# A change to a kernel

A Trainium2 kernel in Tile. Each change is traced through the code before it is run; then its result is given, and at the end why.

## The inputs

From the reference program:

~~~python
D_MODEL = 1024
BATCH = 1
SEQ = 512
DEPTH = 2
DEC_BATCH = 1
DEC_SEQ = 256
PAST_LEN = 128
ATT_HEADS = 4
ATT_QK_DIM = 64
ATT_V_DIM = 128
ATT_WIDTH = ATT_HEADS * ATT_V_DIM
LSTM_HEADS = 4
LSTM_QK_DIM = 64
LSTM_V_DIM = 128
LSTM_WIDTH = LSTM_HEADS * LSTM_V_DIM
MIX_WIDTH = ATT_WIDTH + LSTM_WIDTH
N_GATES = 4 * LSTM_HEADS
COL_WIDTHS = (ATT_HEADS * 2 * ATT_QK_DIM,
              ATT_HEADS * 2 * ATT_QK_DIM,
              ATT_WIDTH,
              LSTM_HEADS * LSTM_QK_DIM,
              LSTM_HEADS * LSTM_QK_DIM,
              LSTM_WIDTH,
              LSTM_WIDTH,
              N_GATES)
IN_WIDTH = 512 + 512 + 512 + 256 + 256 + 512 + 512 + 16
V_COLS = ((1024, 1536), (2048, 2560))
D_FF = 2816
CONV_WIDTH = 3
Q_BLOCK = 128
CHUNK = 128
ALPHA = (2 * DEPTH) ** 0.25
BETA = (8 * DEPTH) ** -0.25
EPS = 1e-5
kernel_name = "hybrid_diffattn_mlstm_encoder"
_drawn_inputs = setup_inputs
def setup_inputs(seed: int = 0) -> dict:
    key = jax.random.key(seed)
    ks = jax.random.split(key, 20)
    f32 = jnp.float32
    nrm = lambda k, shape: jax.random.normal(k, shape, f32)
    col = jnp.arange(IN_WIDTH)
    v_mask = ((col >= V_COLS[0][0]) & (col < V_COLS[0][1])) | ((col >= V_COLS[1][0]) & (col < V_COLS[1][1]))
    col_scale = jnp.where(v_mask, BETA, 1.0).astype(f32)
    w_in = nrm(ks[2], (DEPTH, D_MODEL, IN_WIDTH)) * (D_MODEL ** -0.5) * col_scale
    f_off = jnp.linspace(3.0, 6.0, LSTM_HEADS, dtype=f32)
    zero_h = jnp.zeros((LSTM_HEADS,), f32)
    gate_off = jnp.concatenate([zero_h, f_off, zero_h, f_off])
    gate_bias = gate_off + 0.1 * nrm(ks[3], (DEPTH, N_GATES))
    return {
        "x_prompt": nrm(ks[0], (BATCH, SEQ, D_MODEL)),
        "x_sample": nrm(ks[1], (DEC_BATCH, DEC_SEQ, D_MODEL)),
        "w_in": w_in,
        "gate_bias": gate_bias,
        "lam_q1": 0.1 * nrm(ks[4], (DEPTH, ATT_QK_DIM)),
        "lam_k1": 0.1 * nrm(ks[5], (DEPTH, ATT_QK_DIM)),
        "lam_q2": 0.1 * nrm(ks[6], (DEPTH, ATT_QK_DIM)),
        "lam_k2": 0.1 * nrm(ks[7], (DEPTH, ATT_QK_DIM)),
        "att_norm_g": 1.0 + 0.02 * nrm(ks[8], (DEPTH, ATT_WIDTH)),
        "lstm_norm_g": 1.0 + 0.02 * nrm(ks[9], (DEPTH, LSTM_WIDTH)),
        "w_out": nrm(ks[10], (DEPTH, MIX_WIDTH, D_MODEL)) * (MIX_WIDTH ** -0.5) * BETA,
        "ln1_g": 1.0 + 0.02 * nrm(ks[11], (DEPTH, D_MODEL)),
        "ln1_b": 0.02 * nrm(ks[12], (DEPTH, D_MODEL)),
        "w_gu": nrm(ks[13], (DEPTH, D_MODEL, 2 * D_FF)) * (D_MODEL ** -0.5) * BETA,
        "conv_w": nrm(ks[14], (DEPTH, CONV_WIDTH, D_FF)) * (CONV_WIDTH ** -0.5),
        "conv_b": 0.02 * nrm(ks[15], (DEPTH, D_FF)),
        "w_down": nrm(ks[16], (DEPTH, D_FF, D_MODEL)) * (D_FF ** -0.5) * BETA,
        "ln2_g": 1.0 + 0.02 * nrm(ks[17], (DEPTH, D_MODEL)),
        "ln2_b": 0.02 * nrm(ks[18], (DEPTH, D_MODEL)),
    }
def setup_inputs(seed=0):
    import zlib
    import numpy as np
    out = dict(_drawn_inputs(seed))
    spreads = {}
    factors = {'lam_q1': 4.501,
     'lam_q2': 2.992,
     'lam_k2': 2.793,
     'att_norm_g': 8.0,
     'lstm_norm_g': 8.0,
     'conv_b': 8.0}
    for name, (base, spread) in spreads.items():
        noise = np.random.default_rng([zlib.crc32(name.encode()), seed]).standard_normal(out[name].shape)
        drawn = base * np.exp(spread * noise) if base else spread * noise
        out[name] = __import__('jax').numpy.asarray(drawn.astype(out[name].dtype))
    for name, factor in factors.items():
        out[name] = (out[name] * factor).astype(out[name].dtype)
    return out
~~~

## The kernel

This version passes the check below.

~~~python
import math
from contextlib import ExitStack
import numpy as np
import concourse.bacc as bacc
import concourse.bass as bass
import concourse.tile as tile
from concourse import mybir
from concourse.bass_utils import run_bass_kernel_spmd
from concourse.masks import make_identity
F32 = mybir.dt.float32
F32R = mybir.dt.float32r
AF = mybir.ActivationFunctionType
ALU = mybir.AluOpType
PSUM = bass.MemoryType.PSUM
DEPTH = 2
SA, SB = 512, 256
T = SA + SB
NT = T // 128
D = 1024
DFF = 2816
NFF = DFF // 128
ALPHA = (2 * DEPTH) ** 0.25
EPS = 1e-5
BIG = 1e30
SEQS = ((0, 2), (2, 6))
FF_GROUPS = ((0, 6), (6, 12), (12, 18), (18, 22))
RING = 8
NPAIR = 6
NRAW = 3
WCOL = 1056
LAG = 2
class Weights:
    def __init__(self, nc, raw_pool, hl_pool, items):
        self.nc, self.raw_pool, self.hl_pool, self.items = nc, raw_pool, hl_pool, items
        self.raw, self.hl = {}, {}
        self.n_dma = self.n_conv = self.n_got = self.n_done = 0
    def _dma(self, i):
        ap, n, _ = self.items[i]
        t = self.raw_pool.tile([128, WCOL], F32, tag="raw", name=f"raw{i}")
        self.nc.sync.dma_start(t[:, :n], ap)
        self.raw[i] = t
    def _conv(self, i):
        _, n, dst = self.items[i]
        while self.n_dma <= i:
            self._dma(self.n_dma)
            self.n_dma += 1
        r = self.raw.pop(i)
        if dst is None:
            h = self.hl_pool.tile([128, WCOL], F32R, tag="wh", name=f"wh{i}")[:, :n]
            l = self.hl_pool.tile([128, WCOL], F32R, tag="wl", name=f"wl{i}")[:, :n]
            src = r[:, :n]
            self.hl[i] = (h, l)
        else:
            h, l = dst
            src = r[:, :n].rearrange("p (k t) -> p k t", k=8)
        self.nc.scalar.activation(h, src, AF.Identity)
        self.nc.vector.tensor_tensor(out=l, in0=src, in1=h.bitcast(F32), op=ALU.subtract)
        while self.n_dma < min(len(self.items), i + 1 + NRAW):
            self._dma(self.n_dma)
            self.n_dma += 1
    def pump(self):
        live = sum(1 for j in range(self.n_done, self.n_conv) if self.items[j][2] is None)
        while self.n_conv < len(self.items):
            if self.items[self.n_conv][2] is None:
                if live >= NPAIR:
                    break
                live += 1
            self._conv(self.n_conv)
            self.n_conv += 1
    def get(self, a):
        while self.items[self.n_got][2] is not None:
            self.n_got += 1
        i = self.n_got
        self.n_got += 1
        h, l = self.hl[i]
        return i, h.rearrange("p (a b) -> p a b", a=a), l.rearrange("p (a b) -> p a b", a=a)
    def done(self, i):
        self.hl.pop(i)
        self.n_done = i + 1
        self.pump()
def trunk(ctx, nc, tc, d, o, depth=DEPTH):
    V, S, G, PE = nc.vector, nc.scalar, nc.gpsimd, nc.tensor
    X = mybir.AxisListType.X
    cp = ctx.enter_context(tc.tile_pool(name="const", bufs=1))
    wr = ctx.enter_context(tc.tile_pool(name="wraw", bufs=NRAW))
    wh = ctx.enter_context(tc.tile_pool(name="whl", bufs=NPAIR))
    sm = ctx.enter_context(tc.tile_pool(name="small", bufs=4))
    pp = ctx.enter_context(tc.tile_pool(name="psum", bufs=1, space=PSUM))
    banks = {"d": 3, "s": 2, "t": 1, "u": 1, "L": 1}
    def P(tag, name):
        return pp.tile([128, 512], F32, tag=tag, name=name, bufs=banks[tag])
    actA = cp.tile([128, 8, 2, T], F32R, name="actA")
    items = []
    def unit(ap, n=1024):
        items.append((ap, n, None))
    for t in range(NT):
        tok = slice(t * 128, (t + 1) * 128)
        items.append((d["xT"][t], 1024, (actA[:, :, 0, tok], actA[:, :, 1, tok])))
        if t == 0:
            for u in range(4):
                unit(d["w_c1"][0, u], 1056)
    for l in range(depth):
        if l:
            for u in range(4):
                unit(d["w_c1"][l, u], 1056)
        for u in range(4):
            unit(d["w_av"][l, u])
        for h in range(4):
            unit(d["w_aq"][l, h])
            unit(d["w_ak"][l, h])
            if h == 0:
                for u in range(4):
                    unit(d["w_lv"][l, u])
        for u in range(4):
            unit(d["w_lo"][l, u])
        for hf in range(2):
            for u in range(4):
                unit(d["w_out"][l, hf, u])
        seq = []
        for gi, (f0, f1) in enumerate(FF_GROUPS):
            for f in range(f0, f1):
                seq.append(("f", f))
                if f == f0 and gi:
                    seq.append(("g", gi - 1))
        seq.append(("g", len(FF_GROUPS) - 1))
        for kind, i in seq:
            if kind == "f":
                unit(d["w_g"][l, i])
                unit(d["w_u"][l, i])
            else:
                f0, f1 = FF_GROUPS[i]
                for hf in range(2):
                    for u in range(f0 // 2, f1 // 2):
                        unit(d["w_down"][l, hf, u])
    ffn_seq = seq
    W = Weights(nc, wr, wh, items)
    W.pump()
    ident = cp.tile([128, 128], F32, name="ident")
    make_identity(nc, ident)
    dneg = cp.tile([128, 896], F32, name="dneg")
    G.iota(dneg, [[-1, 896]], base=384, channel_multiplier=1, allow_small_or_imprecise_dtypes=True)
    V.scalar_tensor_tensor(out=dneg, in0=dneg, scalar=-1.0, in1=dneg, op0=ALU.mult, op1=ALU.min)
    tri = cp.tile([128, 2, 128], F32, name="tri")
    G.memset(tri, 0.0)
    for di, sg in ((0, 1), (1, -1)):
        G.affine_select(out=tri[:, di, :], in_=tri[:, di, :], pattern=[[sg, 128]], compare_op=ALU.is_ge, fill=BIG, base=0, channel_multiplier=-sg)
    rmask = cp.tile([128, 384], F32, name="rmask")
    G.memset(rmask, 1.0)
    G.memset(rmask[:, ::128], 0.0)
    sel = cp.tile([64, 4, 128], F32, name="sel")
    G.memset(sel, 0.0)
    for di in range(2):
        for pr in range(2):
            for hh in range(2):
                s = sel[:, di * 2 + pr, hh * 64:(hh + 1) * 64]
                G.affine_select(out=s, in_=s, pattern=[[0, 64]], compare_op=ALU.not_equal, fill=1.0, base=-(di * 32 + pr * 2 + hh), channel_multiplier=1)
    mhalf = cp.tile([128, 8], F32, name="mhalf")
    G.memset(mhalf, -0.5)
    gbias = cp.tile([128, DEPTH, 16], F32, name="gbias")
    nc.sync.dma_start(gbias, d["gate_bias"].partition_broadcast(128))
    attg = cp.tile([128, DEPTH, 4], F32, name="attg")
    nc.sync.dma_start(attg, d["attg"])
    convw = cp.tile([128, DEPTH, NFF, 4], F32, name="convw")
    nc.sync.dma_start(convw, d["conv"])
    nlam = cp.tile([128, DEPTH], F32, name="nlam")
    again = cp.tile([128, DEPTH, 4], F32, name="again")
    with tc.tile_pool(name="lam", bufs=1, reuse_waits="tile") as lm:
        lamv = lm.tile([128, DEPTH, 4, 64], F32, name="lamv")
        nc.sync.dma_start(lamv, d["lam"].partition_broadcast(128))
        lprod = lm.tile([128, DEPTH, 2, 64], F32, name="lprod")
        V.tensor_tensor(out=lprod, in0=lamv[:, :, 0::2, :], in1=lamv[:, :, 1::2, :], op=ALU.mult)
        lsum = sm.tile([128, DEPTH, 2], F32, tag="lsum", name="lsum", bufs=1)
        V.reduce_sum(lsum, lprod, axis=X)
    S.activation(lsum, lsum, AF.Exp)
    V.tensor_tensor(out=nlam, in0=lsum[:, :, 1], in1=lsum[:, :, 0], op=ALU.subtract)
    for l in range(DEPTH):
        li = 0.8 - 0.6 * math.exp(-0.3 * l)
        V.tensor_scalar(nlam[:, l:l + 1], nlam[:, l:l + 1], -li, 1.0, op0=ALU.add, op1=ALU.mult)
        V.tensor_scalar(again[:, l, :], attg[:, l, :], 1.0 - li, 0.0, op0=ALU.mult, op1=ALU.add)
    def xh(k, t, p):
        return actA[:, k, p, t * 128:(t + 1) * 128]
    PASSES = ((0, 0), (0, 1), (1, 0))
    def tok_major(t, units, ps, cols):
        n = 0
        for u, (_, h, l) in enumerate(units):
            for kk in range(2):
                for a, b in PASSES:
                    PE.matmul(ps, xh(u * 2 + kk, t, a), (h, l)[b][:, kk, cols], start=n == 0, stop=n == 23)
                    n += 1
    def feat_major(unit_, psA, psB):
        _, h, l = unit_
        n = 0
        for k in range(8):
            for a, b in ((0, 0), (0, 1), (1, 0)):
                w = (h, l)[a][:, k, :]
                PE.matmul(psB, w, actA[:, k, b, 0:SB], start=n == 0, stop=n == 23)
                PE.matmul(psA, w, actA[:, k, b, SB:T], start=n == 0, stop=n == 23)
                n += 1
    def transposed_split(src, name, tag, hi, lo):
        ps = P(tag, name)
        for i in range(4):
            PE.transpose(ps[:, i * 128:(i + 1) * 128], src[:, i * 128:(i + 1) * 128], ident)
        pv = ps.rearrange("p (a b) -> p a b", a=4)
        S.activation(hi, pv, AF.Identity)
        V.tensor_tensor(out=lo, in0=pv, in1=hi.bitcast(F32), op=ALU.subtract)
    for l in range(depth):
        RA = ExitStack()
        ra = RA.enter_context(tc.tile_pool(name=f"ra{l}", bufs=1, reuse_waits="tile", side="right"))
        hq = ra.tile([128, NT, 512], F32, name="hq")
        av = ra.tile([128, NT, 512], F32, name="av")
        sQ = ra.tile([128, 2, T], F32R, name="sQ")
        sK = ra.tile([128, 2, T], F32R, name="sK")
        kL = ra.tile([128, T], F32R, name="kL")
        LP = ExitStack()
        lp = LP.enter_context(tc.tile_pool(name=f"lp{l}", bufs=1, reuse_waits="tile"))
        vaug = lp.tile([128, NT, 4, 129], F32, name="vaug")
        gt = lp.tile([128, NT, 2, 2, 4], F32, name="gt")
        cols = lp.tile([128, NT, 4, 8], F32, name="cols")
        aB = lp.tile([128, 2, 2, 6], F32, name="aB")
        ssq = lp.tile([128, NT, 4], F32, name="ssq")
        rsl = lp.tile([128, NT, 4], F32, name="rsl")
        cst = {}
        lstmg = lp.tile([128, 512], F32, name="lstmg")
        nc.sync.dma_start(lstmg, d["lstmg"][l].partition_broadcast(128))
        def dense(tag, evac):
            units = [W.get(2) for _ in range(4)]
            for t in range(NT):
                p = P("d", f"{tag}{t}")
                tok_major(t, units, p, slice(0, 512))
                evac(t, p)
                yield
            for u in units:
                W.done(u[0])
        def ev_av(t, p):
            S.copy(av[:, t, :], p)
        def ev_lv(t, p):
            if t == 0:
                G.memset(vaug[:, :, :, 128:129], 1.0)
            V.tensor_copy(vaug[:, t, :, 0:128], p.rearrange("p (h v) -> p h v", h=4))
        def lstm_in():
            units = [W.get(2) for _ in range(4)]
            for t in range(NT):
                p1, p2 = P("d", f"c1a{t}"), P("d", f"c1b{t}")
                tok_major(t, units, p1[:, :272], slice(0, 272))
                tok_major(t, units, p2[:, :256], slice(272, 528))
                S.copy(hq[:, t, 0:256], p1[:, 0:256])
                V.tensor_tensor(out=gt[:, t].rearrange("p a b c -> p (a b c)"), in0=p1[:, 256:272], in1=gbias[:, l, :], op=ALU.add)
                S.activation(hq[:, t, 256:512], p2[:, :256], AF.Identity, scale=0.125)
                yield
            for u in units:
                W.done(u[0])
        def gates():
            GP = ExitStack()
            gp = GP.enter_context(tc.tile_pool(name=f"gp{l}", bufs=1, reuse_waits="tile"))
            f = gt[:, :, :, 1, :]
            g1 = gp.tile([128, NT, 2, 4], F32, name="g1")
            g2 = gp.tile([128, NT, 2, 4], F32, name="g2")
            g3 = gp.tile([128, NT, 2, 4], F32, name="g3")
            V.tensor_scalar(g1, f, 0.0, 1.0, op0=ALU.min, op1=ALU.mult)
            V.tensor_scalar(g2, f, 0.0, 1.0, op0=ALU.max, op1=ALU.mult)
            V.tensor_tensor(out=g1, in0=g1, in1=g2, op=ALU.subtract)
            S.activation(g1, g1, AF.Exp)
            V.tensor_scalar(g2, g1, 1.0, 1.0, op0=ALU.add, op1=ALU.mult)
            S.activation(g3, g2, AF.Ln)
            gs = gp.tile([128, NT, 2, 2, 32], F32, name="gs")
            G.memset(gs, 0.0)
            V.tensor_copy(gs[:, :, 0, :, 0:4], gt[:, :, :, 0, :])
            V.scalar_tensor_tensor(out=g1.rearrange("p a b c -> p (a b c)"), in0=g2.rearrange("p a b c -> p (a b c)"), scalar=-1.0,
                                   in1=g1.rearrange("p a b c -> p (a b c)"), op0=ALU.add, op1=ALU.subtract)
            V.reciprocal(g2, g2)
            V.tensor_tensor(out=g1, in0=g1, in1=g2, op=ALU.mult)
            V.tensor_tensor(out=g3, in0=g3, in1=g1, op=ALU.subtract)
            V.tensor_scalar(g1, f, 0.0, 1.0, op0=ALU.min, op1=ALU.mult)
            V.tensor_tensor(out=gs[:, :, 1, :, 0:4], in0=g1, in1=g3, op=ALU.subtract)
            ig = gp.tile([64, T], F32, name="ig")
            lf = gp.tile([64, T], F32, name="lf")
            mo = gp.tile([64, T], F32, name="mo")
            bc = gp.tile([64, T], F32, name="bc")
            t1 = gp.tile([128, T], F32, name="t1")
            t2 = gp.tile([128, T], F32, name="t2")
            mpe = gp.tile([64, 2, 6], F32, name="mpe")
            ae = gp.tile([64, 6], F32, name="ae")
            for c0, c1 in ((0, 4), (4, 6)):
                ps = P("t", f"gT{c0}")
                n = (c1 - c0) * 128
                for t in range(c0, c1):
                    PE.transpose(ps[:, (t - c0) * 128:(t - c0 + 1) * 128], gs[:, t].rearrange("p a b c -> p (a b c)"), ident)
                S.copy(ig[:, c0 * 128:c1 * 128], ps[0:64, :n])
                V.tensor_copy(lf[:, c0 * 128:c1 * 128], ps[64:128, :n])
            yield
            def rev(ap, a, b):
                return ap[:, b - 1:a - 1 if a else None:-1]
            for a, b in ((0, 384), (384, 768)):
                V.tensor_tensor_scan(bc[0:32, a:b], rmask[0:32, :], lf[0:32, a:b], 0.0, op0=ALU.mult, op1=ALU.add)
                V.tensor_tensor_scan(rev(bc[32:64], a, b), rmask[32:64, :], rev(lf[32:64], a, b), 0.0, op0=ALU.mult, op1=ALU.add)
            for a, b in ((0, SB), (SB, T)):
                V.tensor_tensor_scan(mo[0:32, a:b], lf[0:32, a:b], ig[0:32, a:b], 0.0, op0=ALU.add, op1=ALU.max)
                V.tensor_tensor_scan(rev(mo[32:64], a, b), rev(lf[32:64], a, b), rev(ig[32:64], a, b), 0.0, op0=ALU.add, op1=ALU.max)
            yield
            mp, me = mpe[:, 0, :], mpe[:, 1, :]
            V.memset(mp, 0.0)
            V.tensor_copy(mp[0:32, 1:2], mo[0:32, 127:128])
            V.tensor_copy(mp[0:32, 3:6], mo[0:32, 383::128][:, 0:3])
            V.tensor_copy(mp[32:64, 0:1], mo[32:64, 128:129])
            V.tensor_copy(mp[32:64, 2:5], mo[32:64, 384::128])
            V.tensor_copy(t2[0:64, :], mo)
            mr = lf
            V.tensor_tensor(out=mr, in0=mo, in1=bc, op=ALU.subtract)
            nc.sync.dma_start(d["scr_m"][l, 0:4], mr[0:4])
            nc.sync.dma_start(d["scr_m"][l, 4:8], mr[32:36])
            V.tensor_copy(me[0:32], mr[0:32, 127::128])
            V.tensor_copy(me[32:64], mr[32:64, 0::128])
            V.tensor_tensor(out=t1[0:64, :], in0=ig, in1=bc, op=ALU.subtract)
            def v6(ap):
                return ap.rearrange("p (a b) -> p a b", a=6)
            V.tensor_tensor(out=v6(t1[64:128]), in0=mp.unsqueeze(2).to_broadcast([64, 6, 128]), in1=v6(mr), op=ALU.subtract)
            V.tensor_tensor(out=v6(t2[64:128]), in0=v6(t1[0:64]), in1=me.unsqueeze(2).to_broadcast([64, 6, 128]), op=ALU.subtract)
            V.tensor_tensor(out=ae, in0=mp, in1=me, op=ALU.subtract)
            S.activation(ae, ae, AF.Exp)
            ps = P("t", "aB")
            for i in range(4):
                PE.matmul(ps[:, i * 6:(i + 1) * 6], sel[:, i, :], ae, start=True, stop=True)
            V.tensor_copy(aB.rearrange("p a b c -> p (a b c)"), ps[:, 0:24])
            yield
            for c0, c1 in ((0, 4), (4, 6)):
                for ti, src in ((0, t1), (1, t2)):
                    ps = P("t", f"colT{c0}{ti}")
                    for t in range(c0, c1):
                        PE.transpose(ps[:, (t - c0) * 128:(t - c0 + 1) * 128], src[:, t * 128:(t + 1) * 128], ident)
                    pv = ps[:, :(c1 - c0) * 128].rearrange("p (t k d h) -> p t k d h", k=2, d=2, h=32)
                    for k in range(2):
                        dst = cols[:, c0:c1, ti * 2 + k, :].rearrange("p t (d h) -> p t d h", d=2)
                        if ti == 0 and k == 0:
                            S.copy(dst, pv[:, :, k, :, 0:4])
                        else:
                            S.activation(dst, pv[:, :, k, :, 0:4], AF.Exp, scale=-1.0 if (ti, k) == (1, 0) else 1.0)
                    yield
            GP.close()
        def lstm_states(lc):
            chains = []
            for s0, s1 in SEQS:
                for di in range(2):
                    order = list(range(s0, s1)) if di == 0 else list(range(s1 - 1, s0 - 1, -1))
                    chains.append((di, list(zip(order[:-1], order[1:]))))
            for step in range(3):
                for di, ch in chains:
                    if step >= len(ch):
                        continue
                    c, nxt = ch[step]
                    ke = lc.tile([128, 4, 64], F32, tag="ke", name=f"ke{c}{di}", bufs=2)
                    V.tensor_tensor(out=ke, in0=hq[:, c, 256:512].rearrange("p (h e) -> p h e", h=4),
                                    in1=cols[:, c, 3, di * 4:(di + 1) * 4].unsqueeze(2).to_broadcast([128, 4, 64]), op=ALU.mult)
                    ps = P("L", f"cu{c}{di}")
                    for h in range(4):
                        pr, hh = h // 2, h % 2
                        PE.matmul(ps[hh * 64:(hh + 1) * 64, pr * 256:pr * 256 + 129], ke[:, h, :], vaug[:, c, h, :], start=True, stop=True)
                    cs = lc.tile([128, 2, 129], F32, tag="cst", name=f"cst{nxt}{di}", bufs=8)
                    pv = ps.rearrange("p (a b) -> p a b", a=2)[:, :, 0:129]
                    if step == 0:
                        V.tensor_copy(cs, pv)
                    else:
                        for pr in range(2):
                            V.scalar_tensor_tensor(out=cs[:, pr, :], in0=cst[di, c][:, pr, :], scalar=aB[:, di, pr, c:c + 1], in1=pv[:, pr, :], op0=ALU.mult, op1=ALU.add)
                    cst[di, nxt] = cs
                    yield
        def lstm_out(lc, c):
            tok = slice(c * 128, (c + 1) * 128)
            pt = lc.tile([128, 2, 4, 128], F32, tag="pt", name=f"pt{c}", bufs=2)
            nc.sync.dma_start(pt.rearrange("p a b j -> p (a b) j"), d["scr_m"][l, :, tok].partition_broadcast(128))
            for di in range(2):
                G.tensor_tensor(out=pt[:, di], in0=pt[:, di], in1=tri[:, di, :].unsqueeze(1).to_broadcast([128, 4, 128]), op=ALU.add)
                for h in range(4):
                    S.activation(pt[:, di, h, :], pt[:, di, h, :], AF.Exp, bias=cols[:, c, 0, di * 4 + h:di * 4 + h + 1], scale=-1.0)
            ps = P("t", f"qkT{c}")
            for i in range(4):
                PE.transpose(ps[:, i * 128:(i + 1) * 128], hq[:, c, i * 128:(i + 1) * 128], ident)
            qkt = lc.tile([128, 4, 128], F32, tag="qkt", name=f"qkt{c}", bufs=1)
            S.copy(qkt, ps.rearrange("p (a b) -> p a b", a=4))
            for hh in range(2):
                ps = P("L", f"kq{c}{hh}")
                r = slice(hh * 64, hh * 64 + 64)
                for pr in range(2):
                    PE.matmul(ps[:, pr * 128:(pr + 1) * 128], qkt[r, 2 + pr, :], qkt[r, pr, :], start=True, stop=True)
                pth = pt[:, :, hh::2, :]
                V.tensor_tensor(out=pth, in0=ps[:, 0:256].rearrange("p (a b) -> p a b", a=2).unsqueeze(1).to_broadcast([128, 2, 2, 128]), in1=pth, op=ALU.mult)
            yield
            dirs = [di for di in range(2) if (di, c) in cst]
            qet = lc.tile([128, 4, 128], F32, tag="qet", name=f"qet{c}", bufs=1)
            ps = P("t", f"qeT{c}")
            for di in dirs:
                qe = lc.tile([128, 4, 64], F32, tag="qe", name=f"qe{c}{di}", bufs=2)
                V.tensor_tensor(out=qe, in0=hq[:, c, 0:256].rearrange("p (h e) -> p h e", h=4),
                                in1=cols[:, c, 1, di * 4:(di + 1) * 4].unsqueeze(2).to_broadcast([128, 4, 64]), op=ALU.mult)
                qf = qe.rearrange("p h e -> p (h e)")
                for pr in range(2):
                    i = di * 2 + pr
                    PE.transpose(ps[:, i * 128:(i + 1) * 128], qf[:, pr * 128:(pr + 1) * 128], ident)
            a, b = dirs[0] * 2, dirs[-1] * 2 + 2
            S.copy(qet[:, a:b, :], ps.rearrange("p (a b) -> p a b", a=4)[:, a:b, :])
            yield
            for h in range(4):
                pr, r = h // 2, slice((h % 2) * 64, (h % 2) * 64 + 64)
                pn = P("L", f"num{c}{h}")
                for di in range(2):
                    w = pn[:, di * 256:di * 256 + 129]
                    first = di not in dirs
                    if not first:
                        PE.matmul(w, qet[r, di * 2 + pr, :], cst[di, c][r, pr, :], start=True, stop=False)
                    PE.matmul(w, pt[:, di, h, :], vaug[:, c, h, :], start=first, stop=True)
                den = sm.tile([128, 2], F32, tag="den", name=f"den{c}{h}")
                V.scalar_tensor_tensor(out=den, in0=pn[:, 128::256], scalar=-1.0, in1=cols[:, c, 2, h::4], op0=ALU.mult, op1=ALU.max)
                V.tensor_tensor(out=den, in0=pn[:, 128::256], in1=den, op=ALU.max)
                V.reciprocal(den, den)
                hs = hq[:, c, h * 128:(h + 1) * 128]
                S.activation(hs, pn[:, 0:128], AF.Identity, scale=den[:, 0:1])
                V.scalar_tensor_tensor(out=hs, in0=pn[:, 256:384], scalar=den[:, 1:2], in1=hs, op0=ALU.mult, op1=ALU.add)
                jk = lc.tile([128, 128], F32, tag="jk", name=f"jk{c}{h}", bufs=2)
                S.activation(jk, hs, AF.Square, accum_out=ssq[:, c, h:h + 1])
                if h % 2:
                    yield
            V.tensor_scalar(rsl[:, c], ssq[:, c], 1.0 / 128, EPS, op0=ALU.mult, op1=ALU.add)
            G.tensor_tensor(out=rsl[:, c], in0=rsl[:, c], in1=mhalf[:, 0:4], op=ALU.pow)
            for h in range(4):
                hs = hq[:, c, h * 128:(h + 1) * 128]
                V.scalar_tensor_tensor(out=hs, in0=hs, scalar=rsl[:, c, h:h + 1], in1=lstmg[:, h * 128:(h + 1) * 128], op0=ALU.mult, op1=ALU.mult)
            yield
        def att_in(h):
            qs = 0.125 * 2.0 ** (8.0 * (h + 1) / 4)
            uq, uk = W.get(8), W.get(8)
            pB = P("d", f"aqkB{h}")
            lo_, hi_ = slice(0, 64), slice(64, 128)
            for ui, uu in ((0, uq), (1, uk)):
                pA = P("d", f"aqkA{h}{ui}")
                pBu = pB[:, ui * 256:(ui + 1) * 256]
                feat_major(uu, pA, pBu)
                W.done(uu[0])
                for ps, tk in ((pBu, slice(0, SB)), (pA, slice(SB, T))):
                    if ui == 0:
                        S.activation(sQ[lo_, 0, tk], ps[lo_], AF.Identity, scale=qs)
                        S.activation(sQ[hi_, 1, tk], ps[hi_], AF.Identity, scale=qs)
                        V.scalar_tensor_tensor(out=sQ[hi_, 0, tk], in0=ps[lo_], scalar=qs, in1=sQ[lo_, 0, tk].bitcast(F32), op0=ALU.mult, op1=ALU.subtract)
                        V.scalar_tensor_tensor(out=sQ[lo_, 1, tk], in0=ps[hi_], scalar=qs, in1=sQ[hi_, 1, tk].bitcast(F32), op0=ALU.mult, op1=ALU.subtract)
                    else:
                        S.copy(sK[lo_, 0, tk], ps[lo_])
                        S.copy(sK[hi_, 1, tk], ps[hi_])
                        S.copy(sK[hi_, 0, tk], ps[lo_])
                        S.copy(sK[lo_, 1, tk], ps[hi_])
                        V.tensor_tensor(out=kL[lo_, tk], in0=ps[lo_], in1=sK[lo_, 0, tk].bitcast(F32), op=ALU.subtract)
                        V.tensor_tensor(out=kL[hi_, tk], in0=ps[hi_], in1=sK[hi_, 1, tk].bitcast(F32), op=ALU.subtract)
        def att(h):
            slope = 2.0 ** (-8.0 * (h + 1) / 4)
            for s0, s1 in SEQS:
                nq = s1 - s0
                n = nq * 128
                keys = slice(s0 * 128, s1 * 128)
                pu = P("u", f"u{h}{s0}")
                ssu = sm.tile([128, 4], F32, tag="ssu", name=f"ssu{h}{s0}")
                sm0 = sm.tile([128, 4], F32, tag="sm0", name=f"sm0{h}{s0}")
                for qt in range(nq):
                    qtok = slice((s0 + qt) * 128, (s0 + qt + 1) * 128)
                    tp = ra.tile([128, 2, 512], F32, tag="tp", name=f"tp{h}{s0}{qt}", bufs=2)
                    mx = sm.tile([128, 2], F32, tag="mx", name=f"mx{h}{s0}{qt}")
                    su = sm.tile([128, 2], F32, tag="su", name=f"su{h}{s0}{qt}")
                    for c in range(2):
                        ps = P("s", f"s{h}{s0}{qt}{c}")
                        r = slice(c * 64, (c + 1) * 64)
                        PE.matmul(ps[:, :n], sQ[:, c, qtok], sK[:, c, keys], start=True, stop=False)
                        PE.matmul(ps[:, :n], sQ[r, c, qtok], kL[r, keys], start=False, stop=True)
                        V.tensor_tensor_reduce(out=tp[:, c, :n], in0=ps[:, :n], in1=dneg[:, 384 - 128 * qt:384 - 128 * qt + n], scale=1.0, scalar=-3e38,
                                               op0=ALU.add, op1=ALU.max, accum_out=mx[:, c:c + 1])
                    V.tensor_scalar(mx, mx, -slope, 1.0, op0=ALU.mult, op1=ALU.mult)
                    for c in range(2):
                        S.activation(tp[:, c, :n], tp[:, c, :n], AF.Exp, bias=mx[:, c:c + 1], scale=slope, accum_out=su[:, c:c + 1])
                    cc = sm.tile([128, 1], F32, tag="cc", name=f"cc{h}{s0}{qt}")
                    V.reciprocal(cc, su[:, 1:2])
                    V.scalar_tensor_tensor(out=cc, in0=su[:, 0:1], scalar=nlam[:, l:l + 1], in1=cc, op0=ALU.mult, op1=ALU.mult)
                    V.tensor_copy(sm0[:, qt:qt + 1], su[:, 0:1])
                    V.scalar_tensor_tensor(out=tp[:, 0, :n], in0=tp[:, 1, :n], scalar=cc, in1=tp[:, 0, :n], op0=ALU.mult, op1=ALU.add)
                    pa = P("t", f"aT{h}{s0}{qt}")
                    for st in range(nq):
                        PE.transpose(pa[:, st * 128:(st + 1) * 128], tp[:, 0, st * 128:(st + 1) * 128], ident)
                    aT = ra.tile([128, 512], F32, tag="aT", name=f"aT{h}{s0}{qt}", bufs=2)
                    S.copy(aT[:, :n], pa[:, :n])
                    for st in range(nq):
                        PE.matmul(pu[:, qt * 128:(qt + 1) * 128], aT[:, st * 128:(st + 1) * 128], av[:, s0 + st, h * 128:(h + 1) * 128], start=st == 0, stop=st == nq - 1)
                    jk = ra.tile([128, 128], F32, tag="jk", name=f"jka{h}{s0}{qt}", bufs=1)
                    S.activation(jk, pu[:, qt * 128:(qt + 1) * 128], AF.Square, accum_out=ssu[:, qt:qt + 1])
                    yield
                V.tensor_scalar(ssu[:, :nq], ssu[:, :nq], 1.0 / 128, 1.0, op0=ALU.mult, op1=ALU.mult)
                V.tensor_tensor(out=sm0[:, :nq], in0=sm0[:, :nq], in1=sm0[:, :nq], op=ALU.mult)
                V.scalar_tensor_tensor(out=ssu[:, :nq], in0=sm0[:, :nq], scalar=EPS, in1=ssu[:, :nq], op0=ALU.mult, op1=ALU.add)
                G.tensor_tensor(out=ssu[:, :nq], in0=ssu[:, :nq], in1=mhalf[:, 0:nq], op=ALU.pow)
                ao = ra.tile([128, 512], F32, tag="aT", name=f"ao{h}{s0}", bufs=2)
                V.tensor_tensor(out=ao[:, :n].rearrange("p (a b) -> p a b", b=128), in0=pu[:, :n].rearrange("p (a b) -> p a b", b=128),
                                in1=ssu[:, :nq].unsqueeze(2).to_broadcast([128, nq, 128]), op=ALU.mult)
                pt_ = P("t", f"aoT{h}{s0}")
                for qt in range(nq):
                    PE.transpose(pt_[:, qt * 128:(qt + 1) * 128], ao[:, qt * 128:(qt + 1) * 128], ident)
                S.activation(av[:, s0:s1, h * 128:(h + 1) * 128], pt_[:, :n].rearrange("p (a b) -> p a b", b=128), AF.Identity, scale=again[:, l, h:h + 1])
        def weave(*gens):
            live = [[0, n, i, g] for i, (g, n) in enumerate(gens)]
            while live:
                e = min(live, key=lambda e: ((e[0] + 0.5) / e[1], e[2]))
                e[0] += 1
                if next(e[3], live) is live:
                    live.remove(e)
        def chain(*gens):
            for g in gens:
                yield from g
        weave((lstm_in(), 7))
        weave((gates(), 8), (dense("av", ev_av), 7))
        CPX = ExitStack()
        lc = CPX.enter_context(tc.tile_pool(name=f"lc{l}", bufs=1, reuse_waits="tile"))
        att_in(0)
        weave((att(0), 7), (dense("lv", ev_lv), 7))
        att_in(1)
        weave((att(1), 7), (chain(lstm_states(lc), lstm_out(lc, 0), lstm_out(lc, 1)), 19))
        att_in(2)
        weave((att(2), 7), (chain(*[lstm_out(lc, c) for c in range(2, NT)]), 21))
        CPX.close()
        LP.close()
        LB = ExitStack()
        lb = LB.enter_context(tc.tile_pool(name=f"lb{l}", bufs=1, reuse_waits="tile"))
        actB = lb.tile([128, 8, 2, T], F32R, name="actB")
        def split_att(h):
            src = av[:, :, h * 128:(h + 1) * 128]
            hi, lo = (actB[:, h, i, :].rearrange("p (t q) -> p t q", t=NT) for i in range(2))
            for a, b in SEQS:
                S.copy(hi[:, a:b], src[:, a:b])
                V.tensor_tensor(out=lo[:, a:b], in0=src[:, a:b], in1=hi[:, a:b].bitcast(F32), op=ALU.subtract)
            yield
        def ev_lo(t, p):
            tok = slice(t * 128, (t + 1) * 128)
            e = ra.tile([128, 512], F32, tag="sg", name=f"sg{t}", bufs=1)
            S.activation(e, p, AF.Exp, scale=-1.0)
            V.tensor_scalar(e, e, 1.0, 1.0, op0=ALU.add, op1=ALU.mult)
            V.reciprocal(e, e)
            V.tensor_tensor(out=e, in0=e, in1=hq[:, t, :], op=ALU.mult)
            transposed_split(e, f"loT{t}", "L", actB[:, 4:8, 0, tok], actB[:, 4:8, 1, tok])
        att_in(3)
        weave((att(3), 7), (dense("lo", ev_lo), 7), (chain(*[split_att(h) for h in range(3)]), 4))
        weave((split_att(3), 1))
        RA.close()
        RB = ExitStack()
        rb = RB.enter_context(tc.tile_pool(name=f"rb{l}", bufs=1, reuse_waits="tile", side="right"))
        acc = rb.tile([128, NT, 1024], F32, name="acc")
        lng = rb.tile([128, 1024], F32, name="lng")
        lnb = rb.tile([128, 1024], F32, name="lnb")
        xres = d["x"] if l == 0 else d["scr_x"]
        for t in range(NT):
            nc.sync.dma_start(acc[:, t, :], xres[t * 128:(t + 1) * 128])
        nc.sync.dma_start(lng, d["ln1_g"][l].partition_broadcast(128))
        nc.sync.dma_start(lnb, d["ln1_b"][l].partition_broadcast(128))
        stats = {}
        def half_stats(t, hf, nm):
            if hf == 0:
                stats[t] = sm.tile([128, 2, 6], F32, tag="bs", name=f"bs{nm}{t}", bufs=NT)
            V.bn_stats(stats[t][:, hf, :], acc[:, t, hf * 512:(hf + 1) * 512])
        def layer_norm(t, nm):
            a = acc[:, t, :]
            mv = sm.tile([128, 2], F32, tag="mv", name=f"mv{nm}{t}")
            rs = sm.tile([128, 1], F32, tag="rs", name=f"rs{nm}{t}")
            V.bn_aggr(mv, stats.pop(t))
            G.tensor_scalar(rs, mv[:, 1:2], EPS, 1.0, op0=ALU.add, op1=ALU.mult)
            G.tensor_tensor(out=rs, in0=rs, in1=mhalf[:, 0:1], op=ALU.pow)
            V.scalar_tensor_tensor(out=a, in0=a, scalar=mv[:, 0:1], in1=lng, op0=ALU.subtract, op1=ALU.mult)
            V.scalar_tensor_tensor(out=a, in0=a, scalar=rs, in1=lnb, op0=ALU.mult, op1=ALU.add)
        def to_actA(t, nm):
            tok = slice(t * 128, (t + 1) * 128)
            for i in range(2):
                transposed_split(acc[:, t, i * 512:(i + 1) * 512], f"{nm}T{t}{i}", "tu"[i], actA[:, 4 * i:4 * i + 4, 0, tok], actA[:, 4 * i:4 * i + 4, 1, tok])
        for hf in range(2):
            units = [W.get(2) for _ in range(4)]
            for t in range(NT):
                p = P("d", f"wo{hf}{t}")
                n = 0
                for u, (_, wh_, wl_) in enumerate(units):
                    for kk in range(2):
                        k = u * 2 + kk
                        for a, b in PASSES:
                            PE.matmul(p, actB[:, k, a, t * 128:(t + 1) * 128], (wh_, wl_)[b][:, kk, :], start=n == 0, stop=n == 23)
                            n += 1
                z = acc[:, t, hf * 512:(hf + 1) * 512]
                if t == NT - 1:
                    for u in units:
                        W.done(u[0])
                V.scalar_tensor_tensor(out=z, in0=z, scalar=ALPHA, in1=p, op0=ALU.mult, op1=ALU.add)
                half_stats(t, hf, f"a{l}")
                if hf:
                    layer_norm(t, f"a{l}")
                    if t >= LAG:
                        to_actA(t - LAG, f"y{l}")
        for t in range(NT - LAG, NT):
            to_actA(t, f"y{l}")
        FT = ExitStack()
        ft = FT.enter_context(tc.tile_pool(name=f"ft{l}", bufs=2, reuse_waits="tile"))
        def ff_tile(f):
            ug, uu = W.get(8), W.get(8)
            pg, pu, pb = P("d", f"g{f}"), P("L" if f % 2 else "d", f"up{f}"), P("s", f"gb{f}")
            feat_major(ug, pg, pb[:, 0:256])
            W.done(ug[0])
            feat_major(uu, pu, pb[:, 256:512])
            W.done(uu[0])
            w0, w1, w2, cb = (convw[:, l, f, i:i + 1] for i in range(4))
            c = ft.tile([128, T], F32, tag="c", name=f"c{f}")
            hm = ft.tile([128, T], F32, tag="hm", name=f"hm{f}")
            for ps, a, b in ((pb, 0, SB), (pg, SB, T)):
                n = b - a
                S.activation(c[:, a:b], ps[:, 0:n], AF.Identity, bias=cb, scale=w1)
                V.scalar_tensor_tensor(out=c[:, a + 1:b], in0=ps[:, 0:n - 1], scalar=w0, in1=c[:, a + 1:b], op0=ALU.mult, op1=ALU.add)
                V.scalar_tensor_tensor(out=c[:, a:b - 1], in0=ps[:, 1:n], scalar=w2, in1=c[:, a:b - 1], op0=ALU.mult, op1=ALU.add)
            S.activation(c, c, AF.Gelu)
            V.tensor_tensor(out=hm[:, 0:SB], in0=pb[:, 256:512], in1=c[:, 0:SB], op=ALU.mult)
            V.tensor_tensor(out=hm[:, SB:T], in0=pu, in1=c[:, SB:T], op=ALU.mult)
            hi, lo = actB[:, f % RING, 0, :], actB[:, f % RING, 1, :]
            S.activation(hi, hm, AF.Identity)
            V.tensor_tensor(out=lo, in0=hm, in1=hi.bitcast(F32), op=ALU.subtract)
        def down(gi):
            f0, f1 = FF_GROUPS[gi]
            last = gi == len(FF_GROUPS) - 1
            nn = (f1 - f0) * 3
            us = [[W.get(2) for _ in range((f1 - f0) // 2)] for _ in range(2)] if last else None
            for step in ([(hf, t) for t in range(NT) for hf in range(2)] if last else [(hf, t) for hf in range(2) for t in range(NT)]):
                hf, t = step
                if not last and t == 0:
                    units = [W.get(2) for _ in range((f1 - f0) // 2)]
                elif last:
                    units = us[hf]
                p = P("d" if last else "tu"[(hf * NT + t) % 2], f"dn{gi}{hf}{t}")
                n = 0
                for u, (_, wh_, wl_) in enumerate(units):
                    for kk in range(2):
                        sl = (f0 + u * 2 + kk) % RING
                        for a, b in PASSES:
                            PE.matmul(p, actB[:, sl, a, t * 128:(t + 1) * 128], (wh_, wl_)[b][:, kk, :], start=n == 0, stop=n == nn - 1)
                            n += 1
                z = acc[:, t, hf * 512:(hf + 1) * 512]
                if t == NT - 1 and (hf or not last):
                    for u in (us[0] + us[1] if last else units):
                        W.done(u[0])
                if gi == 0:
                    V.scalar_tensor_tensor(out=z, in0=z, scalar=ALPHA, in1=p, op0=ALU.mult, op1=ALU.add)
                else:
                    V.tensor_tensor(out=z, in0=z, in1=p, op=ALU.add)
                if last:
                    half_stats(t, hf, f"b{l}")
                if last and hf:
                    layer_norm(t, f"b{l}")
                    rows = slice(t * 128, (t + 1) * 128)
                    if l < depth - 1:
                        nc.sync.dma_start(d["scr_x"][rows], acc[:, t, :])
                        if t >= LAG:
                            to_actA(t - LAG, f"x{l}")
                    elif t < SB // 128:
                        nc.sync.dma_start(o["out_1_dram"][rows], acc[:, t, :])
                    else:
                        nc.sync.dma_start(o["out_0_dram"][(t * 128 - SB):(t * 128 - SB + 128)], acc[:, t, :])
        first_down = True
        for kind, i in ffn_seq:
            if kind == "f":
                ff_tile(i)
            else:
                if first_down:
                    nc.sync.dma_start(lng, d["ln2_g"][l].partition_broadcast(128))
                    nc.sync.dma_start(lnb, d["ln2_b"][l].partition_broadcast(128))
                    first_down = False
                down(i)
        if l < depth - 1:
            for t in range(NT - LAG, NT):
                to_actA(t, f"x{l}")
        FT.close()
        LB.close()
        RB.close()
def _layout(x_prompt, x_sample, w_in, gate_bias, lam_q1, lam_k1, lam_q2, lam_k2, att_norm_g, lstm_norm_g, w_out,
            ln1_g, ln1_b, w_gu, conv_w, conv_b, w_down, ln2_g, ln2_b):
    c = np.ascontiguousarray
    x = np.concatenate([x_sample[0], x_prompt[0]], axis=0)
    L = w_in.shape[0]
    def rows2(w):
        k, n = w.shape[1:]
        return c(w.reshape(L, k // 256, 2, 128, n).transpose(0, 1, 3, 2, 4)).reshape(L, k // 256, 128, 2 * n)
    def halves(w):
        return c(np.stack([rows2(w[:, :, :512]), rows2(w[:, :, 512:])], axis=1))
    def colblocks(w):
        m = w.shape[2] // 128
        return c(w.reshape(L, 8, 128, m, 128).transpose(0, 3, 2, 1, 4)).reshape(L, m, 128, 1024)
    a = {
        "x": c(x),
        "xT": c(x.reshape(NT, 128, 8, 128).transpose(0, 3, 2, 1)).reshape(NT, 128, 1024),
        "w_c1": rows2(np.concatenate([w_in[:, :, 1536:1792], w_in[:, :, 3072:3088], w_in[:, :, 1792:2048]], axis=2)),
        "w_lv": rows2(w_in[:, :, 2048:2560]),
        "w_av": rows2(w_in[:, :, 1024:1536]),
        "w_lo": rows2(w_in[:, :, 2560:3072]),
        "w_aq": colblocks(w_in[:, :, 0:512]),
        "w_ak": colblocks(w_in[:, :, 512:1024]),
        "w_out": halves(w_out),
        "w_g": colblocks(w_gu[:, :, :DFF]),
        "w_u": colblocks(w_gu[:, :, DFF:]),
        "w_down": halves(w_down),
        "gate_bias": c(gate_bias),
        "lam": c(np.stack([lam_q1, lam_k1, lam_q2, lam_k2], axis=1)),
        "attg": c(att_norm_g.reshape(L, 4, 128).transpose(2, 0, 1)),
        "lstmg": c(lstm_norm_g),
        "conv": c(np.concatenate([conv_w, conv_b[:, None]], axis=1).reshape(L, 4, NFF, 128).transpose(3, 0, 2, 1)),
        "ln1_g": c(ln1_g), "ln1_b": c(ln1_b), "ln2_g": c(ln2_g), "ln2_b": c(ln2_b),
    }
    return a
def build(arrays, depth=DEPTH):
    nc = bacc.Bacc("TRN2", target_bir_lowering=False, num_devices=1, dynamic_dma_scratch_size=1024)
    d = {k: nc.dram_tensor(f"in_{k}_dram", v.shape, F32, kind="ExternalInput").ap() for k, v in arrays.items()}
    o = {"out_0_dram": nc.dram_tensor("out_0_dram", (SA, D), F32, kind="ExternalOutput").ap(),
         "out_1_dram": nc.dram_tensor("out_1_dram", (SB, D), F32, kind="ExternalOutput").ap()}
    d["scr_m"] = nc.dram_tensor("scr_m", (DEPTH, 8, T), F32, kind="Internal").ap()
    d["scr_x"] = nc.dram_tensor("scr_x", (T, D), F32, kind="Internal").ap()
    with tile.TileContext(nc) as tc:
        with ExitStack() as ctx:
            trunk(ctx, nc, tc, d, o, depth)
    return nc
def kernel(**inputs):
    arrays = _layout(**{k: np.asarray(v) for k, v in inputs.items()})
    nc = build(arrays)
    r = run_bass_kernel_spmd(nc, [{f"in_{k}_dram": v for k, v in arrays.items()}], core_ids=[0])
    return (r.results[0]["out_0_dram"][None], r.results[0]["out_1_dram"][None])
~~~

## The check

Each version is built for the chip and then run in the instruction-level simulator with its race detector on. The run must end, and the outputs must be finite and agree with the reference within bounds. A version can fail by a data race, a semaphore race, a deadlock, NaN or inf, wrong values, a read of memory that it has not written, or a refusal by the build. The simulator fills memory that was never written with NaN and refuses most reads of bytes that still belong to an earlier tile. Tile gives a tile its slot at its first write; tiles of one tag take their slots in the order in which the code first writes them, while other ready work may be reordered; a deadlock over slots is found when the kernel is built.

## Change 1, to the kernel above

~~~diff
--- before.py
+++ after.py
@@ -350,7 +350,7 @@
                     ke = lc.tile([128, 4, 64], F32, tag="ke", name=f"ke{c}{di}", bufs=2)
                     V.tensor_tensor(out=ke, in0=hq[:, c, 256:512].rearrange("p (h e) -> p h e", h=4),
                                     in1=cols[:, c, 3, di * 4:(di + 1) * 4].unsqueeze(2).to_broadcast([128, 4, 64]), op=ALU.mult)
-                    ps = P("L", f"cu{c}{di}")
+                    ps = P("Lt"[di], f"cu{c}{di}")
                     for h in range(4):
                         pr, hh = h // 2, h % 2
                         PE.matmul(ps[hh * 64:(hh + 1) * 64, pr * 256:pr * 256 + 129], ke[:, h, :], vaug[:, c, h, :], start=True, stop=True)
@@ -377,7 +377,7 @@
             qkt = lc.tile([128, 4, 128], F32, tag="qkt", name=f"qkt{c}", bufs=1)
             S.copy(qkt, ps.rearrange("p (a b) -> p a b", a=4))
             for hh in range(2):
-                ps = P("L", f"kq{c}{hh}")
+                ps = P("Lt"[hh], f"kq{c}{hh}")
                 r = slice(hh * 64, hh * 64 + 64)
                 for pr in range(2):
                     PE.matmul(ps[:, pr * 128:(pr + 1) * 128], qkt[r, 2 + pr, :], qkt[r, pr, :], start=True, stop=True)
@@ -398,26 +398,33 @@
             a, b = dirs[0] * 2, dirs[-1] * 2 + 2
             S.copy(qet[:, a:b, :], ps.rearrange("p (a b) -> p a b", a=4)[:, a:b, :])
             yield
-            for h in range(4):
-                pr, r = h // 2, slice((h % 2) * 64, (h % 2) * 64 + 64)
-                pn = P("L", f"num{c}{h}")
-                for di in range(2):
-                    w = pn[:, di * 256:di * 256 + 129]
+            pd = P("t", f"den{c}")
+            den = sm.tile([128, 2, 4], F32, tag="den", name=f"den{c}")
+            for di in range(2):
+                pn = P("L", f"num{c}{di}")
+                for h in range(4):
+                    pr, r = h // 2, slice((h % 2) * 64, (h % 2) * 64 + 64)
+                    w, wd = pn[:, h * 128:(h + 1) * 128], pd[:, di * 4 + h:di * 4 + h + 1]
                     first = di not in dirs
                     if not first:
-                        PE.matmul(w, qet[r, di * 2 + pr, :], cst[di, c][r, pr, :], start=True, stop=False)
-                    PE.matmul(w, pt[:, di, h, :], vaug[:, c, h, :], start=first, stop=True)
-                den = sm.tile([128, 2], F32, tag="den", name=f"den{c}{h}")
-                V.scalar_tensor_tensor(out=den, in0=pn[:, 128::256], scalar=-1.0, in1=cols[:, c, 2, h::4], op0=ALU.mult, op1=ALU.max)
-                V.tensor_tensor(out=den, in0=pn[:, 128::256], in1=den, op=ALU.max)
-                V.reciprocal(den, den)
-                hs = hq[:, c, h * 128:(h + 1) * 128]
-                S.activation(hs, pn[:, 0:128], AF.Identity, scale=den[:, 0:1])
-                V.scalar_tensor_tensor(out=hs, in0=pn[:, 256:384], scalar=den[:, 1:2], in1=hs, op0=ALU.mult, op1=ALU.add)
-                jk = lc.tile([128, 128], F32, tag="jk", name=f"jk{c}{h}", bufs=2)
-                S.activation(jk, hs, AF.Square, accum_out=ssq[:, c, h:h + 1])
-                if h % 2:
-                    yield
+                        PE.matmul(w, qet[r, di * 2 + pr, :], cst[di, c][r, pr, 0:128], start=True, stop=False)
+                        PE.matmul(wd, qet[r, di * 2 + pr, :], cst[di, c][r, pr, 128:129], start=True, stop=False)
+                    PE.matmul(w, pt[:, di, h, :], vaug[:, c, h, 0:128], start=first, stop=True)
+                    PE.matmul(wd, pt[:, di, h, :], vaug[:, c, h, 128:129], start=first, stop=True)
+                dv, pdv = den[:, di, :], pd[:, di * 4:di * 4 + 4]
+                V.scalar_tensor_tensor(out=dv, in0=pdv, scalar=-1.0, in1=cols[:, c, 2, di * 4:di * 4 + 4], op0=ALU.mult, op1=ALU.max)
+                V.tensor_tensor(out=dv, in0=pdv, in1=dv, op=ALU.max)
+                V.reciprocal(dv, dv)
+                for h in range(4):
+                    hs = hq[:, c, h * 128:(h + 1) * 128]
+                    w, sc = pn[:, h * 128:(h + 1) * 128], den[:, di, h:h + 1]
+                    if di == 0:
+                        S.activation(hs, w, AF.Identity, scale=sc)
+                    else:
+                        V.scalar_tensor_tensor(out=hs, in0=w, scalar=sc, in1=hs, op0=ALU.mult, op1=ALU.add)
+                        jk = lc.tile([128, 128], F32, tag="jk", name=f"jk{c}{h}", bufs=2)
+                        S.activation(jk, hs, AF.Square, accum_out=ssq[:, c, h:h + 1])
+                yield
             V.tensor_scalar(rsl[:, c], ssq[:, c], 1.0 / 128, EPS, op0=ALU.mult, op1=ALU.add)
             G.tensor_tensor(out=rsl[:, c], in0=rsl[:, c], in1=mhalf[:, 0:4], op=ALU.pow)
             for h in range(4):
~~~

### Trace

1. The hunks.
- Hunk 1, `lstm_states`: `cu` goes to tag "L" for di=0 and tag "t" for di=1. Each tag has one bank.
- Hunk 2, `lstm_out`: `kq` goes to "L" for hh=0 and "t" for hh=1.
- Hunk 3: the loop over heads becomes a loop over di. New `pd` sits in "t" and uses columns 0..7. `pn` in "L" holds four heads of 128 columns. `den` becomes [128,2,4]. The matmuls split into value and denominator parts, and yields now follow each di.

2. The other users of "t" in these weaves.
`weave((att(1), 7), (chain(lstm_states..., lstm_out 0, 1), 19))` and the att(2) weave interleave with `att`. `att` uses `pa = P("t", aT...)`, written by transposes and read by `S.copy(aT...)` within one segment. It also uses `pt_ = P("t", aoT...)`, written and read in the segment that follows a sequence's last yield. With one bank, a "t" tile kept live across a yield is the case to look for.

3. Hunk 1.
`ps` is written by four matmuls and read by `V.tensor_copy(cs, pv)` or the `scalar_tensor_tensor`, all before the `yield`. The tile is complete when the segment ends. The written region is both partition halves, columns 0:129 and 256:385, and `pv` reads exactly that. Closed.

4. Hunk 2.
`qkT{c}` in "t" is read only by `S.copy(qkt, ...)`. `kq{c}1` then takes "t" after that copy, which depends on nothing later. Its reader is the `tensor_tensor` before the yield. hh=0 uses row tile 0 and hh=1 uses row tile 64, now in different banks. No cycle forms here.

5. Hunk 3: the life of `pd`.
`pd` is first written in the di=0 segment, then `yield`, then written and read again in the di=1 segment. Does an `att` segment fall between them? Weave keys are (count+0.5)/n.
- Weave 2: att keys are 0.071, 0.214, 0.357, 0.5, 0.643, 0.786, 0.929. Chain call k has key (k-0.5)/19.
- `lstm_states` yields 1+1+3+3 = 8 times, calls 1..8. `lstm_out` yields five times (kq, qet, di0, di1, norm), the same count as before. 8+10 = 18, plus the closing call, gives 19.
- c=0: calls 9..13. di0 is call 11 (0.553), di1 is call 12 (0.605). No att key lies between; 0.5 ties with call 10 and goes first by index.
- c=1: di0 is call 16 (0.816), di1 is call 17 (0.868). The att keys 0.786 and 0.929 lie outside.
- Weave 3, n=21: c=2 has calls 3 and 4 (0.119, 0.167), with att at 0.071 and 0.214. c=3 has calls 8 and 9 (0.357, 0.405). att call 3 has key 2.5/7 against 7.5/21, both 5/14 and correctly rounded to the same float, so index 0 goes first, before di0. The next att key is 0.5.
- c=4 has calls 13 and 14 (0.595, 0.643). att call 5 has key 4.5/7 = 9/14, and 13.5/21 = 9/14 as well. This is a tie, and `e[2]` puts att (index 0) first. att call 5 therefore runs between di0 and di1 of c=4.
- c=5 has calls 18 and 19 (0.833, 0.881), with att at 0.786 and 0.929 outside.

6. Following c=4.
att calls: 1 and 2 are sequence (0,2) qt 0 and 1. Call 3 is that epilogue plus qt0 of (2,6), call 4 is qt1, call 5 is qt2. Call 5 first writes `pa` = aT222 in "t", which needs the only "t" bank. `den4` (`pd`) holds it until its di=1 readers finish. Those depend on the di=1 matmuls, which come later in program order.
Can the di=1 work go ahead of `pa`? Ready work may be reordered, while first writes within a tag are fixed in order. `pd` was first written before `pa`, so its later writes break no tag order. What di=1 needs:
- `pn` = num41 in "L": it follows num40, whose readers are the di=0 activations. att never uses "L".
- `pt`, `qet`, `cst[1,4]`, `vaug`: written earlier.
- `den` (sm, tag "den", bufs 4): written at di0, and att does not touch it.
- `cols`: written long before.
- `jk`: lc pool, bufs 2, separate from att's `jk` in `ra`, and not a reader of `pd`.
None of these waits on `pa` or on its consumers. The scheduler can issue the di=1 matmuls and vector ops, release `pd`, then give `pa` the bank. The slot graph has no cycle, so this is a stall and not a deadlock.

7. Accumulation bits.
The Trainium skill, PSUM — Partial Sum Buffer, says a start matmul clears the bits of the whole bank on its quadrants and leaves the data. In `pn`, head h starts, finishes with its next `pn` write, and head h+1 starts afterwards. Writes to one bank of one PSUM tile are kept in order. The same holds in `pd`. The `w` and `wd` groups interleave but lie in different banks. When di is not in `dirs` (c=0 di0, c=1 di1, c=2 di0, c=5 di1), single start/stop matmuls are used. The di=1 starts in `pd` come after columns 0..3 are finished. Values stay intact.

8. Row tiles in one bank.
That skill page warns that TensorE writes from different row tiles of one tiling mode into one bank and quadrant collide. Before the change, each `pn` saw only one `r`. Now `qet[r]` alternates rows 0:64 for h=0, 64:128 for h=1, and so on, all into one `pn` bank and one `pd` bank, with 128 output partitions.
Order in `pn` for c=3, di=0: h0 rows 0:64 start; h0 `pt` full 128 rows; h1 rows 64:128 start; h1 full. A full-array matmul sits between any two 64-row matmuls of different tiles, and it uses all row groups. The Trainium skill, TensorE: Matmul & The Clock Gate, states that matmuls start and end in program order. Still, no semaphore separates the h0 and h1 row-tile writes, and they go to disjoint columns of one bank. Only queue order and the intervening full matmul lie between them. The Trainium skill does not say that a full matmul fences them. The original kept `kq` in separate tiles per `hh` and `pn` per head, so no tile there mixed row tiles 0 and 64. This remains open as a bank conflict, first at c=0, di=1, h=1.

9. Operand legality and values.
The `wd` matmuls have one fp32 output column and a one-column moving slice. `pdv` is the only PSUM input of each vector op that reads it. `cols[:, c, 2, di*4:di*4+4]` matches index di*4+h of the old `h::4`. `hs` at di=0 overwrites `hq[:, c]` after the `qe` and `qkT` reads, and after `ke` by dependency. di=1 adds onto it, so the arithmetic is unchanged. `den` grows by 24 bytes of data per partition.

10. Weighing.
The c=4 interleave closes because di=1 needs nothing from att call 5, though it rests on reordering around the blocked `pa`. Values and bits are right. The riskiest new access is the `qet[r]` matmul for h=1 into the bank that h=0 wrote from the other row tile. The full-row `pt` matmul issued between them occupies every row group, and with in-order starts and ends it most likely keeps them apart. The forecast is a narrow pass, with a PSUM conflict and a slot deadlock as the alternatives.

Verdict before the run: it passes the check (chance of passing: 50 in 100).

### Result

The version failed with a data race.

~~~text
PsumBankConflict: PSUM bank conflict (core 0): PE WRITE(den0_1749) and the earlier PE WRITE(den0_1749) both use PSUM bank 3, partitions 0-31, and nothing orders them: the earlier instruction is PE instruction #1049 and engine PE is only synchronized with PE instructions through #1044. PSUM collision: two Tensor Engine matmuls from different row tiles (stationary operands at SBUF partitions 0 and 64, tiling mode 64x128) write the same PSUM bank quadrant (partitions 0-127 and 0-127) without ordering. The PE array runs different row tiles of one tiling mode concurrently; on trn2 this is NRT error 1004 (PSUM_COLLISION) at 4 or more fp32 columns per matmul and silently wrong sums at 1-2 columns.
Prior Instruction I-1769 :  PE Matmult wait:S[DVE_49]>=225 out=[dt.float32@den0_1749_set+4:[[512, 128], [1, 1]]] in=[dt.float32@cst01_1550_set+128:[[258, 64], [1, 1]], dt.float32@qet0_1742_set+256:[[512, 64], [1, 128]]] start_tensor_calc=True stop_tensor_calc=False tile_size=(64, 128) tile_position=(0, 0) 
Current Instruction I-1773 :  PE Matmult out=[dt.float32@den0_1749_set+5:[[512, 128], [1, 1]]] in=[dt.float32@cst01_1550_set+16640:[[258, 64], [1, 1]], dt.float32@qet0_1742_set+33024:[[512, 64], [1, 128]]] start_tensor_calc=True stop_tensor_calc=False tile_size=(64, 128) tile_position=(64, 0) 
~~~

## Trying a fix

Step 8 found this fault. I-1769 and I-1773 are the `wd` matmuls of h=0 and h=1 at c=0, di=1: columns 4 and 5 of `den0`, bank 3, SBUF starts 0 and 64. PE is synchronized only through #1044, before #1049. Each bank of `pd` and `pn` must receive one `r` between evacuations.

~~~diff
--- before.py
+++ after.py
@@ -399,11 +399,12 @@
             S.copy(qet[:, a:b, :], ps.rearrange("p (a b) -> p a b", a=4)[:, a:b, :])
             yield
-            pd = P("t", f"den{c}")
-            den = sm.tile([128, 2, 4], F32, tag="den", name=f"den{c}")
-            for di in range(2):
-                pn = P("L", f"num{c}{di}")
-                for h in range(4):
-                    pr, r = h // 2, slice((h % 2) * 64, (h % 2) * 64 + 64)
-                    w, wd = pn[:, h * 128:(h + 1) * 128], pd[:, di * 4 + h:di * 4 + h + 1]
+            for hh in range(2):
+                r = slice(hh * 64, hh * 64 + 64)
+                pd = P("t", f"den{c}{hh}")
+                den = sm.tile([128, 4], F32, tag="den", name=f"den{c}{hh}")
+                pn = P("L", f"num{c}{hh}")
+                for di, pr in ((0, 0), (0, 1), (1, 0), (1, 1)):
+                    h, j = pr * 2 + hh, di * 2 + pr
+                    w, wd = pn[:, j * 128:(j + 1) * 128], pd[:, j:j + 1]
                     first = di not in dirs
                     if not first:
@@ -412,11 +413,12 @@
                     PE.matmul(w, pt[:, di, h, :], vaug[:, c, h, 0:128], start=first, stop=True)
                     PE.matmul(wd, pt[:, di, h, :], vaug[:, c, h, 128:129], start=first, stop=True)
-                dv, pdv = den[:, di, :], pd[:, di * 4:di * 4 + 4]
-                V.scalar_tensor_tensor(out=dv, in0=pdv, scalar=-1.0, in1=cols[:, c, 2, di * 4:di * 4 + 4], op0=ALU.mult, op1=ALU.max)
+                dv, pdv = den, pd[:, 0:4]
+                V.scalar_tensor_tensor(out=dv, in0=pdv, scalar=-1.0, in1=cols[:, c, 2, hh::2], op0=ALU.mult, op1=ALU.max)
                 V.tensor_tensor(out=dv, in0=pdv, in1=dv, op=ALU.max)
                 V.reciprocal(dv, dv)
-                for h in range(4):
+                for di, pr in ((0, 0), (0, 1), (1, 0), (1, 1)):
+                    h, j = pr * 2 + hh, di * 2 + pr
                     hs = hq[:, c, h * 128:(h + 1) * 128]
-                    w, sc = pn[:, h * 128:(h + 1) * 128], den[:, di, h:h + 1]
+                    w, sc = pn[:, j * 128:(j + 1) * 128], den[:, j:j + 1]
                     if di == 0:
                         S.activation(hs, w, AF.Identity, scale=sc)
~~~

Each `pd` and `pn` now sees one `r` besides full-row matmuls, and the vector and scalar readers separate hh=0 from hh=1 in each bank. `hh::2` selects columns in the same order as j. Both tiles end their life before the yield, so no attention segment falls inside it; yields stay at two and `pn` fills exactly 512 columns. The remaining risk is queue order of accumulation groups inside a bank, which the original relied on too. Chance of passing: 87 in 100.

The patched version passed the check.

The run confirms that one `r` per `pd` and `pn` tile ends the reported conflict; the patched version was not run on a chip. This cures the fault, as the readers of hh=0 now come between the row tiles. It gives up four heads per `pn` and one `pd` for all of c: hh=1 now waits for the "t" bank too. The `pn` part was not tested alone.

## Why change 1 failed

The deciding rule is in the message and in the Trainium skill, PSUM — Partial Sum Buffer: different row tiles may not access one bank at once, and software must synchronize them. Before the change each head had its own `pn`, so one tile saw one `r`, and the bank passed on only after that tile's readers.

For trn2 the message gives silently wrong sums for such a collision at 1-2 columns; whether the intervening full-row matmul prevents the overlap there was not run.

The trace in hindsight. Step 8 found the hazard and its place: "This remains open as a bank conflict, first at c=0, di=1, h=1." Step 10 then leaned to a pass without a line that supports it: the full-row `pt` matmul "most likely keeps them apart". That took queue order plus a full-array matmul for a fence. In-order start and end does not exclude overlap: the message states that the PE array runs different row tiles of one tiling mode concurrently. With no reader or slot handover between h=0 and h=1 inside one `pd` tile, the steps called for a data race forecast.

Step 8 wrote out the order for `pn`; the reported pair is in `pd`. The weave counts of step 5 hold. The c=4 interleave of step 6 gave no deadlock at the build, and in the patched version no `pd` lives across a yield.

To carry over. When a change lets several matmuls write one PSUM bank, list the row count and start partition of each one's stationary operand. If different row tiles of one tiling mode, such as the 64-row tiles at partitions 0 and 64 here, write the same bank and quadrant with no wait, explicit drain or slot handover between them, count it as a conflict, even with a full-row matmul issued in between.
